# A change to a kernel

A Trainium2 kernel in raw Bass. Each change is traced through the code before it is run; then its result is given, and at the end why.

## The inputs

From the reference program:

~~~python
D_MODEL = 1024
BATCH = 1
SEQ = 512
DEPTH = 1
DEC_BATCH = 1
DEC_SEQ = 2048
PAST_LEN = 128
D_PLE = 256
RW_HEADS = 8
RW_HEAD_DIM = 64
RW_WIDTH = RW_HEADS * RW_HEAD_DIM
W_LORA = 64
A_LORA = 64
RW_CONV_COLS = 3 * RW_WIDTH + 2 * W_LORA + A_LORA
DA_HEADS = 4
DA_QK_DIM = 64
DA_V_DIM = 2 * DA_QK_DIM
DA_WIDTH = DA_HEADS * DA_V_DIM
MIX_WIDTH = RW_WIDTH + DA_WIDTH
IN_COLS = RW_CONV_COLS + RW_WIDTH + 4 * DA_WIDTH
CONV_WIDTH = 3
Q_BLOCK = 128
NORM_EPS = 1e-6
LN_X_EPS = 64e-5
KK_EPS = 1e-12
ALIBI_MAX_BIAS = 8.0
kernel_name = 'hybrid_rwkv7_diffattn_encoder'
_drawn_inputs = setup_inputs
def setup_inputs(seed: int = 0) -> dict:
    key = jax.random.key(seed)
    ks = jax.random.split(key, 32)
    f32 = jnp.float32
    def nrm(k, shape, s):
        return s * jax.random.normal(k, shape, f32)
    return {
        'x_prompt': nrm(ks[0], (BATCH, SEQ, D_MODEL), 1.0),
        'x_sample': nrm(ks[1], (DEC_BATCH, DEC_SEQ, D_MODEL), 1.0),
        'p_prompt': nrm(ks[2], (DEPTH, BATCH, SEQ, D_PLE), 1.0),
        'p_sample': nrm(ks[3], (DEPTH, DEC_BATCH, DEC_SEQ, D_PLE), 1.0),
        'norm_pre': 1.0 + nrm(ks[4], (DEPTH, D_MODEL), 0.05),
        'w_in': nrm(ks[5], (DEPTH, D_MODEL, IN_COLS), D_MODEL ** -0.5),
        'w_out': nrm(ks[6], (DEPTH, MIX_WIDTH, D_MODEL), MIX_WIDTH ** -0.5),
        'rw_conv_w': jnp.array([0.25, 1.0, 0.25], f32)[None, :, None]
                     + nrm(ks[7], (DEPTH, CONV_WIDTH, RW_CONV_COLS), 0.05),
        'rw_conv_b': nrm(ks[8], (DEPTH, RW_CONV_COLS), 0.01),
        'rw_w0': nrm(ks[9], (DEPTH, 2, RW_WIDTH), 1.0) - 0.5,
        'rw_w_up': nrm(ks[10], (DEPTH, 2, W_LORA, RW_WIDTH), 0.5 * W_LORA ** -0.5),
        'rw_a0': nrm(ks[11], (DEPTH, RW_WIDTH), 0.1),
        'rw_a_up': nrm(ks[12], (DEPTH, A_LORA, RW_WIDTH), 0.5 * A_LORA ** -0.5),
        'rw_k_k': 0.85 + nrm(ks[13], (DEPTH, RW_WIDTH), 0.05),
        'rw_k_a': 1.0 + nrm(ks[14], (DEPTH, RW_WIDTH), 0.05),
        'rw_r_k': nrm(ks[15], (DEPTH, RW_HEADS, RW_HEAD_DIM), 0.1),
        'rw_ln_g': 1.0 + nrm(ks[16], (DEPTH, RW_WIDTH), 0.05),
        'rw_ln_b': nrm(ks[17], (DEPTH, RW_WIDTH), 0.01),
        'da_q_norm': 1.0 + nrm(ks[18], (DEPTH, 2, DA_QK_DIM), 0.05),
        'da_k_norm': 1.0 + nrm(ks[19], (DEPTH, 2, DA_QK_DIM), 0.05),
        'da_lambda': nrm(ks[20], (DEPTH, 4, DA_QK_DIM), 0.1),
        'da_subln': 1.0 + nrm(ks[21], (DEPTH, DA_V_DIM), 0.05),
        'ple_proj': nrm(ks[22], (DEPTH, D_PLE, D_MODEL), D_PLE ** -0.5),
        'ple_norm': 1.0 + nrm(ks[23], (DEPTH, D_MODEL), 0.05),
        'ple_gate_w': nrm(ks[24], (DEPTH, D_MODEL, D_MODEL), D_MODEL ** -0.5),
        'ple_gate_b': nrm(ks[25], (DEPTH, D_MODEL), 0.01),
    }
def setup_inputs(seed=0):
    import zlib
    import numpy as np
    out = dict(_drawn_inputs(seed))
    spreads = {}
    factors = {'rw_conv_b': 8.0,
     'rw_a0': 3.01,
     'rw_k_k': 43.654,
     'rw_ln_g': 3.323,
     'rw_ln_b': 35.426,
     'da_q_norm': 4.342,
     'da_k_norm': 4.274,
     'da_subln': 4.184,
     'ple_norm': 2.705,
     'ple_gate_b': 35.044}
    for name, (base, spread) in spreads.items():
        noise = np.random.default_rng([zlib.crc32(name.encode()), seed]).standard_normal(out[name].shape)
        drawn = base * np.exp(spread * noise) if base else spread * noise
        out[name] = __import__('jax').numpy.asarray(drawn.astype(out[name].dtype))
    for name, factor in factors.items():
        out[name] = (out[name] * factor).astype(out[name].dtype)
    return out
~~~

## The kernel

This version passes the check below. Parts that the changes do not touch are left out, as marked.

~~~python
import concourse.bass as bass
from concourse import mybir
from contextlib import ExitStack
F32 = mybir.dt.float32
ALU = mybir.AluOpType
ACT = mybir.ActivationFunctionType
AX = mybir.AxisListType
D_MODEL = 1024
D_PLE = 256
RW_HEADS, RW_DIM = 8, 64
RW_WIDTH = RW_HEADS * RW_DIM
LORA = 64
CONV_COLS = 3 * RW_WIDTH + 3 * LORA
DA_HEADS, DA_DIM = 4, 64
DA_WIDTH = DA_HEADS * 2 * DA_DIM
IN_COLS = CONV_COLS + RW_WIDTH + 4 * DA_WIDTH
P = 128
# ... lines 18 to 23 left out
class Phase:
# ... lines 25 to 33 left out
    def sb(self, name, shape):
        return self.ctx.enter_context(self.nc.sbuf_tensor(f"{self.name}_{name}", shape, F32))
    def banks(self, name, n):
        return [self.ctx.enter_context(self.nc.psum_tensor(f"{self.name}_{name}{i}", [P, 512], F32)) for i in range(n)]
# ... lines 38 to 52 left out
def vector_table(nc, rows, psum, eng_dma, sem, conv_w, conv_b, w0, a0, k_k, k_a, r_k):
    n = 0
    def load(dst, src):
        nonlocal n
        eng_dma.dma_start(dst, src).then_inc(sem, 16)
        n += 1
    full = CONV_COLS // P
    for i in range(4):
        v = conv_b[0] if i == 3 else conv_w[0, i]
        load(rows[14 * i:14 * i + full, :], v[0:full * P].rearrange("(m p) -> m p", p=P))
        load(rows[14 * i + full:14 * i + full + 1, 0:CONV_COLS - full * P], v[full * P:CONV_COLS].unsqueeze(0))
    load(rows[T_W0:T_W0 + 8, :], w0[0].rearrange("d (g p) -> (d g) p", p=P))
    for at, v in ((T_A0, a0[0]), (T_KK, k_k[0]), (T_KA, k_a[0])):
        load(rows[at:at + 4, :], v.rearrange("(g p) -> g p", p=P))
    load(rows[T_RK:T_RK + 4, :], r_k[0].rearrange("(g h) c -> g (h c)", h=2))
    return n
def conv_phase(nc, pack_room, corner_room, w, x_pair, qk_first, u_room, early, tokens, sequences, x_d, norm_pre, w_in, ident_d, uT_d, packs, ablk, w_up, a_up, vectors, table, full):
# ... lines 70 to 73 left out
    NK = NB * G
# ... lines 75 to 77 left out
    with Phase(nc, "cv") as ph:
# ... lines 79 to 84 left out
        rows = ph.sb("rows", [T_END, P])
# ... lines 86 to 89 left out
        ident = ph.sb("ident", [P, P])
# ... lines 91 to 128 left out
        R, V = 0, 1
# ... lines 130 to 133 left out
        def products(engine, k, d, signal):
# ... lines 135 to 138 left out
            for at, v, e in ((a_at, a[:, A, :, :], up[:, :, d, prev:prev + P]), (b_at, a[:, BV, :, :], dn[:, :, d, cur:cur + P]),
                             (r_at, c[:, R, :, :], up[:, :, d, cur:cur + P]), (b_at + P, a[:, K, :, :], dn[:, :, d, cur:cur + P])):
# ... lines 141 to 157 left out
        def _(sp):
# ... lines 159 to 163 left out
            sp.dma_start(ident[:, :], ident_d).then_inc(s["const"], 16)
# ... lines 165 to 173 left out
            assert vector_table(nc, rows, None, sp, s["tab"], *vectors) == 13
# ... lines 175 to 190 left out
            def store_corners(k):
                b, g = k // G, k % G
                sp.wait_ge(s["am_evac"], 2 * k + 2)
                for d in range(2):
                    for h in range(2):
                        src = ab[:, d, h, :, :] if k < NK - 1 else ab_last[:, d, h, :, :]
                        sp.dma_start(ab_v[g][d][h][b], src).then_inc(s["ab_stored"], 16)
# ... lines 198 to 233 left out
        def _(pool):
# ... lines 235 to 240 left out
            nc.gpsimd.memset(rows[:, :], 0.0).then_inc(s["cleared"], 1)
# ... lines 242 to 269 left out
        def _(act):
# ... lines 271 to 285 left out
            def first(dst, src, m, signal):
                r = LAST if m == 13 else P
                nc.scalar.activation(dst, src[0:r, 1:BT + 1], ACT.Identity, bias=table[0:r, T_BIAS + m:T_BIAS + m + 1],
# ... lines 289 to 301 left out
            def column(k, i):
# ... lines 303 to 313 left out
                dst = kc[k % 2][:, :] if i == 1 else vr[k % 3][:, V if i else R, :, :].rearrange("p q t -> p (q t)")
# ... lines 315 to 397 left out
        def _(dve):
# ... lines 399 to 424 left out
            def tap(src, dst, m, signal, rws=P):
                st.step(nc.vector.scalar_tensor_tensor(dst, src[0:rws, 0:BT], table[0:rws, T_CONV + m:T_CONV + m + 1], dst, ALU.mult, ALU.add))
                st.settle()
                nc.vector.scalar_tensor_tensor(dst, src[0:rws, 2:BT + 2], table[0:rws, T_CONV + 28 + m:T_CONV + 29 + m],
# ... lines 429 to 433 left out
            def taps(k, i):
                dve.wait_ge(s["first"], 3 * k + i + 1)
                dst = kc[k % 2][:, :] if i == 1 else vr[k % 3][:, V if i else R, :, :].rearrange("p q t -> p (q t)")
# ... lines 437 to 458 left out
            def pack(k):
                g = k % G
                a, r = ak[k % 2], vr[k % 3][:, R, :, :]
# ... lines 462 to 540 left out
        def _(pe):
            def x_turn(c, grp):
# ... lines 543 to 553 left out
                for j in range(4):
                    col = 4 * grp + j
                    last = nc.tensor.transpose(turns[:, j * P:(j + 1) * P], x_of[c][:, col * P:(col + 1) * P], ident[:, :])
# ... lines 557 to 583 left out
            def logits(k):
                c = slice(k % G * P, k % G * P + P)
# ... lines 586 to 591 left out
            def rates(k):
                c = slice(k % G * P, k % G * P + P)
# ... lines 594 to 606 left out
            def corners(k):
# ... lines 608 to 615 left out
                for d in range(2):
                    a_at, b_at = PK_AR + 256 * d + P * A_SLOT[d], PK_BK + 256 * d
                    rows_at, cols_at = (b_at, a_at) if d == 0 else (a_at, b_at)
                    for q in range(NQ):
                        for i in range(2):
                            for h in range(2):
                                hs = slice(64 * h, 64 * h + 64)
# ... lines 623 to 643 left out
            if NE:
                pe.wait_ge(s["xn"], 2)
                for j in range(KC):
                    last = nc.tensor.transpose(lg[0][:, j * NE:(j + 1) * NE], edge_x[0:NE, j * P:(j + 1) * P], ident[0:NE, 0:NE])
# ... lines 648 to 658 left out
            nc.tensor.transpose(stb[:, 0:T_END], rows[:, :], ident[0:T_END, 0:T_END]).then_inc(s["tr_ready"], 1)
# ... lines 660 to 689 left out
def rest_phase(nc, following, room, w_in_place, first_u, qk, u_room, early, late, tokens, uT_d, w_in, q_gain, k_gain, ident_d, q_kT, v_tok, gates, ablk, tblk, nblk):
# ... lines 691 to 693 left out
    B = 64
    SHORT = 9
    with Phase(nc, "rs") as ph:
# ... lines 697 to 704 left out
        ident = ph.sb("ident", [P, P])
# ... lines 706 to 711 left out
        tr = ph.banks("tr", 2)
# ... lines 713 to 740 left out
        def _(sp):
# ... lines 742 to 759 left out
            def store_solved(j):
                sp.wait_ge(s["turned"], 4 * j + 4)
                for d in range(2):
                    one, two = (tt[j % 2], al[j % 2]) if d == 0 else (al[j % 2], tt[j % 2])
                    lanes = slice(64 * d, 64 * d + 64)
# ... lines 765 to 774 left out
            sp.dma_start(ident[:, :], ident_d).then_inc(s["const"], 16)
# ... lines 776 to 813 left out
        def _(act):
            def turned(t):
# ... lines 816 to 820 left out
                for h in range(DA_HEADS):
                    nc.scalar.activation(qk_out[t % 2][:, 0, h, :], tr[0][:, h * P:h * P + P], ACT.Identity, scale=gains[:, h:h + 1]).then_inc(s["tr_evac"], 1)
                act.wait_ge(s["tr_ready"], 2 * t + 2)
                nc.scalar.activation(qk_out[t % 2][:, 1, :, :].rearrange("p h t -> p (h t)"), tr[1][:, :], ACT.Identity, scale=gains[:, 4:5]).then_inc(s["tr_evac"], 1)
# ... lines 825 to 861 left out
            def turned_part(t, i):
                if t - 1 in finished:
                    j, rows = finished[t - 1], slice(B // 4 * i, B // 4 * i + B // 4)
                    if i == 0:
                        act.wait_ge(s["solved"], j + 1)
                    nc.scalar.copy(al[j % 2][:, rows, :], tt[j % 2][:, :, rows].rearrange("p j t -> p t j")).then_inc(s["turned"], 1)
# ... lines 868 to 942 left out
        def _(pe):
            def turn(t):
                pe.wait_ge(s["qkn"], 16 * t + 16)
                for i in range(2):
                    if t:
                        pe.wait_ge(s["tr_evac"], 5 * t - (1 - i))
                    for h in range(4):
                        last = nc.tensor.transpose(tr[i][:, h * P:(h + 1) * P], qk[t % 2][:, (4 * i + h) * P:(4 * i + h + 1) * P], ident[:, :])
                    last.then_inc(s["tr_ready"], 1)
            for n, (t, u) in enumerate(order):
                b, half = t // 2, slice(t % 2 * P, t % 2 * P + P)
# ... lines 954 to 977 left out
class UnitAhead:
    def __init__(self, nc, pack_room, mask_room, packs, tblk, nblk, ident_d):
# ... lines 980 to 986 left out
        self.ident = mask_room[:, 896:1024]
        self.s = {n: nc.alloc_semaphore(f"un_{n}") for n in ("in0", "in1", "in2", "st0", "st1", "st2", "ident", "masked", "zeroed")}
# ... lines 989 to 1007 left out
    def load_ident(self, sp):
        sp.dma_start(self.ident, self.ident_d).then_inc(self.s["ident"], 16)
    def load_pack(self, sp, n, pk):
        sp.dma_start(pk, self.packs[n]).then_inc(self.s[f"in{n % 3}"], 16)
    def load_solved(self, sp, n):
        for i in range(2):
            r = slice(64 * i, 64 * i + 64)
            sp.dma_start(self.tt[n % 3][r, :, 64 * i:64 * i + 64], self.t_v[self.lane(n)][i]).then_inc(self.s[f"st{n % 3}"], 16)
def unit_phase(nc, ahead, sequences, tokens, packs, tblk, nblk, carry, local, kept, ident_d, full, idle, late):
# ... lines 1017 to 1019 left out
    with Phase(nc, "un") as ph:
        ident, mask, tt = ahead.ident, ahead.mask, ahead.tt
# ... lines 1022 to 1037 left out
        tr = [wb, xq]
# ... lines 1039 to 1057 left out
        def carry_at(n, rows, d, first, last):
            if n < NCH:
                return carry_out[n % 2][rows, d, first:last]
            return kept[rows, n - NCH, d, first:last]
# ... lines 1062 to 1071 left out
        def halves(h):
            return slice(64 * h, 64 * h + 64), slice(64 - 64 * h, 128 - 64 * h)
# ... lines 1074 to 1153 left out
        def _(act):
            def own(n, h):
# ... lines 1156 to 1159 left out
                nc.scalar.copy(carry_at(n, hs, slice(0, 2), 192, 256), ob[h][hs, 384:512].rearrange("p (d c) -> p d c", d=2)).then_inc(s["own_evac"], 1)
# ... lines 1161 to 1170 left out
            def turned(n):
# ... lines 1172 to 1175 left out
                for h in range(2):
                    nc.scalar.copy(tk[n % 3][:, TK_HEAD[h]:TK_HEAD[h] + TK_ONE], tr[h][:, 0:TK_ONE]).then_inc(s["tk_evac"], 1)
# ... lines 1178 to 1207 left out
        def _(dve):
# ... lines 1209 to 1214 left out
            def solved(n):
                dve.wait_ge(s["q_ready"], 2 * (n + 1))
                for d in range(2):
                    r, c = slice(64 * d, 64 * d + 64), slice(64 - 64 * d, 128 - 64 * d)
# ... lines 1219 to 1256 left out
        def _(pe):
            pe.wait_ge(s["ident"], 16)
            mm = nc.tensor.matmul
            def turned(n):
# ... lines 1261 to 1267 left out
                for h in range(2):
                    hs, ys = halves(h)
                    mm(tr[h][:, TK_BONUS:TK_BONUS + 2], p_[hs, PK_RKK:PK_RKK + P], pair[hs, :], start=True, stop=True)
                blocks = [PK_V] + [PK_AR + 256 * d + P * A_SLOT[d] for d in range(2)] + [PK_BK + 256 * (k % 2) + P * (k // 2) for k in range(4)]
                for k, at in enumerate(blocks):
                    for h in range(2):
                        hs, ys = halves(h)
                        last = nc.tensor.transpose(tr[h][:, 64 * k:64 * k + 64], p_[hs, at:at + P], ident[hs, hs])
# ... lines 1276 to 1292 left out
            def applied(n):
# ... lines 1294 to 1297 left out
                for d in range(2):
                    for h in range(2):
                        u = 2 * d + h
                        for c in range(2):
                            cs = slice(64 * c, 64 * c + 64)
# ... lines 1303 to 1305 left out
            def off_blocks(n):
# ... lines 1307 to 1312 left out
                for h in range(2):
                    for d in range(2):
                        e = slice(64 - 64 * d, 128 - 64 * d)
# ... lines 1316 to 1318 left out
            def inner(n):
# ... lines 1320 to 1323 left out
                for d in range(2):
                    for h in range(2):
                        for c in range(2):
                            cs = slice(64 * c, 64 * c + 64)
# ... lines 1328 to 1330 left out
            def joined(n):
# ... lines 1332 to 1335 left out
                for h in range(2):
                    for d in range(2):
                        r, e = slice(64 * d, 64 * d + 64), slice(64 - 64 * d, 128 - 64 * d)
# ... lines 1339 to 1394 left out
def chain_phase(nc, units, tokens, sequences, carry, local, kept, y, following, ident, ident_d):
    G = RW_WIDTH // P
    NCH = tokens // P
    with Phase(nc, "ch") as ph:
# ... lines 1399 to 1403 left out
        s = {n: ph.sem(n) for n in ("carry1", "carry2", "carry3", "h_ready", "h_evac", "y_ready", "y_evac", "first_stored", "ident")}
# ... lines 1405 to 1412 left out
        def carry_at(t, chunk, rows, d, g, a, b):
            if g == 0:
                return cb[t % 4][rows, d, a:b]
            return kept[rows, (g - 1) * NCH + chunk[d], d, a:b]
        @block.sync
        def _(sp):
# ... lines 1419 to 1423 left out
            sp.dma_start(ident[:, :], ident_d).then_inc(s["ident"], 16)
# ... lines 1425 to 1428 left out
            sp.wait_ge(s["ident"], 16)
# ... lines 1430 to 1469 left out
        def _(pe):
            for i, first, t, chunk, last in steps:
# ... lines 1472 to 1475 left out
                for d, g, h in units:
                    hs, u = slice(64 * h, 64 * h + 64), G * d + g
# ... lines 1478 to 1481 left out
                for d, g, h in units:
                    hs, ys = slice(64 * h, 64 * h + 64), slice(64 - 64 * h, 128 - 64 * h)
                    ins = nc.tensor.matmul(yb[2 * (t % 2) + d][ys, P * g:P * g + P], old[hs, G * d + g, :], carry_at(t, chunk, hs, d, g, 0, P), start=True, stop=True)
                ins.then_inc(s["y_ready"], 1)
class Ahead:
    def __init__(self, nc, ctx, name, first, count, q_kT, v_tok, last=False, spare=None):
        t0, S, HD = first * P, count * P, DA_HEADS
        self.nc, self.S = nc, S
        def room(n, used, least):
            return ctx.enter_context(nc.sbuf_tensor(f"{name}_{n}", [P, max(used, least) if last else used], F32))
        self.k_room, self.v_room = room("kT", HD * S, KC * D_MODEL), room("v", count * DA_WIDTH, KC * D_MODEL)
        self.q0_room, self.wide_room = room("qz0", HD * P, 0), room("wide", 2 * S - P, 3584)
        self.nd_room, self.sc_room = [spare[:, 2048 * i:2048 * i + 2048] for i in range(2)] if last else (None, None)
        self.kT = self.k_room[:, 0:HD * S].rearrange("p (h t) -> p h t", h=HD)
        self.v = self.v_room[:, 0:count * DA_WIDTH].rearrange("p (c n) -> p c n", n=DA_WIDTH)
        self.q0 = self.q0_room[:, :].rearrange("p (h t) -> p h t", h=HD)
        self.wide = self.wide_room[:, 0:2 * S - P]
        self.s = {n: nc.alloc_semaphore(f"{name}_{n}") for n in ("k0", "k1", "k2", "k3", "v0", "v1", "v2", "v3", "q0", "wide0", "wide1", "y_stored")}
        self.q_v = q_kT[0:DA_WIDTH, t0:t0 + S].rearrange("(h r) (c t) -> c r h t", r=P, t=P)
        self.k_v = q_kT[DA_WIDTH:2 * DA_WIDTH, t0:t0 + S].rearrange("(h r) t -> r h t", r=P)
        self.v_v = v_tok[t0:t0 + S].rearrange("(c p) n -> p c n", p=P)
# ... lines 1503 to 1509 left out
    def places(self):
        self.nc.gpsimd.iota(self.wide[:, :], pattern=[[-1, 2 * self.S - P]], base=self.S - P, channel_multiplier=1,
                            allow_small_or_imprecise_dtypes=True).then_inc(self.s["wide0"], 1)
    def distances(self, dve, part):
        width = (2 * self.S - P) // 8
        columns = self.wide[:, part * width:(part + 1) * width]
        dve.wait_ge(self.s["wide0"], 1)
        self.nc.vector.scalar_tensor_tensor(columns, columns, -1.0, columns, ALU.mult, ALU.min).then_inc(self.s["wide1"], 1)
class OutputAhead:
    def __init__(self, nc, ctx, idle, last, spare, y, o_tok, local, gates, rows, w_out):
        G = RW_WIDTH // P
        self.nc, self.last, self.G = nc, last, G
# ... lines 1522 to 1535 left out
        self.s = {n: nc.alloc_semaphore(f"fn_{n}") for n in ("in_y0", "in_o0", "in_y", "rows", "wo0", "wo1", "t_wo", "y_turned", "y_evac", "centred", "sq_o", "sum_o", "sq_y",
                                                             "var", "root", "mixed", "first_step")}
        ln_g_d, ln_b_d, subln_d = rows[0:3]
# ... lines 1539 to 1545 left out
    def load(self, sp):
        sp.dma_start(self.y0, self.y_from[0]).then_inc(self.s["in_y0"], 16)
        for dst, src in self.mixed_from:
            sp.dma_start(dst, src).then_inc(self.s["in_o0"], 16)
        for dst, src in self.row_from:
            sp.dma_start(dst, src).then_inc(self.s["rows"], 16)
    def load_weights(self, sp, scored, before, per_head):
        sp.wait_ge(self.s["var"], 1)
        sp.dma_start(self.yb, self.y_from[1]).then_inc(self.s["in_y"], 16)
        for i in range(4):
            head = min(DA_HEADS - 1, (2048 * (i + 1) - 1) // self.last.S)
            sp.wait_ge(scored, before + per_head * (head + 1))
            sp.dma_start(self.wo[:, 2 * i:2 * i + 2, :], self.w_from[:, 2 * i:2 * i + 2, :]).then_inc(self.s[f"wo{i // 2}"], 16)
    def landed(self, sp):
        for n, count in (("in_y0", 16), ("in_o0", 80), ("in_y", 16), ("rows", 48), ("wo0", 32), ("wo1", 32)):
            sp.wait_ge(self.s[n], count)
    def turn(self, pe, banks, ident):
        pe.wait_ge(self.s["in_y0"], 16)
        for i in range(2):
            for k in range(self.G):
                last = self.nc.tensor.transpose(banks[i][:, k * P:(k + 1) * P], self.y0[:, i, k * P:(k + 1) * P], ident[:, :])
# ... lines 1567 to 1584 left out
    def vector_part(self, dve, steps, part, turned, all_turned):
# ... lines 1586 to 1615 left out
        if part == 6:
            dve.wait_ge(s["rows"], 48)
# ... lines 1618 to 1627 left out
        if part == 10:
            steps.step(tt(os_, os_, self.subln[:, :].unsqueeze(1).broadcast_to([P, 8, P]), ALU.mult))
        if part == 11:
            steps.settle()
            steps.step(tt(y, y, both(self.ln_b[:, :]), ALU.add))
        if part == 12:
            steps.step(tt(o, o, self.gt[1], ALU.mult))
        if part == 13:
            steps.settle()
            steps.step(tt(y, y, self.bonus[:, :, :, :].rearrange("p c g d -> p c (g d)"), ALU.add))
        t1, t2, t4 = self.wt
        def quarter(i, j):
            return self.wo[:, 4 * i:4 * i + 4, 512 * j:512 * j + 512]
        if part == 14:
            steps.settle()
            self.nc.vector.scalar_tensor_tensor(y, y, 0.5, self.gt[0], ALU.mult, ALU.mult).then_inc(s["mixed"], 1)
            dve.wait_ge(s["wo0"], 32)
            tt(t1, quarter(0, 1), quarter(0, 0), ALU.subtract).then_inc(s["t_wo"], 1)
        if part == 15:
            dve.wait_ge(s["t_wo"], 1)
            dve.wait_ge(s["wo1"], 32)
            tt(t2, quarter(1, 1), t1, ALU.subtract).then_inc(s["t_wo"], 1)
            tt(quarter(0, 1), quarter(1, 1), quarter(0, 1), ALU.subtract).then_inc(s["t_wo"], 1)
            dve.wait_ge(turned, all_turned)
            dve.wait_ge(s["t_wo"], 2)
            tt(t4, quarter(1, 0), t2, ALU.subtract).then_inc(s["t_wo"], 1)
def attention_phase(nc, name, first, count, q_kT, o_tok, lam_d, ident, here, following, output):
    S = count * P
    W = min(S, 1024)
    NG = S // W
    PIECES = W // 512
    GP = 2 * NG * PIECES
    R = max(1, S // 1024)
    BR = count // R
    t0 = first * P
    HD = DA_HEADS
    LAST = count * HD
    SHARED = 1024 if R == 2 else S
    with Phase(nc, name) as ph:
        kT, v, wide = here.kT, here.v, here.wide
        qz = [here.q0, ph.sb("qz1", [P, HD, P])]
        sc0 = [here.sc_room if output else ph.sb("sca0", [P, S])] + [ph.sb(f"sca{i}", [P, S]) for i in range(1, 4)]
        sc1 = [ph.sb(f"scb{i}", [P, S]) for i in range(2)]
        attT = [ph.sb(f"attT{i}", [P, count, P]) for i in range(2)]
        o = [ph.sb(f"o{i}", [P, DA_WIDTH]) for i in range(2)]
        mx = ph.sb("mx", [P, 2, 2])
        o2 = ph.sb("o2", [P, 2, P])
        nm = ph.sb("nm", [P, 2, 2])
        rs = ph.sb("rs", [P, 2, 2])
        ri = ph.sb("ri", [P, HD, 2])
        cf = ph.sb("cf", [P, 2])
        lv = ph.sb("lv", [P, 4, DA_DIM])
        ls = ph.sb("ls", [P, 4])
        nlam = ph.sb("nlam", [P, 1])
        gb = [ph.ctx.enter_context(nc.psum_tensor(f"{name}_g{i}", [P, W], F32)) for i in range(2)]
        tb = ph.banks("tb", 2)
        pb = ph.banks("pb", 2)
        s = {n: ph.sem(n) for n in (
            "const", "lam", "lam_exp", "q1", "sc_ready", "red", "exp_done", "half_evac", "att_step", "att_done", "att_pool",
            "tp_ready", "tp_evac", "pv_ready", "pv_evac", "o_done", "stored0", "stored1")}
        s.update(here.s)
        ph.sems.extend(here.s.values())
        block = ph.ctx.enter_context(nc.Block())
        q_v = here.q_v
        o_v = o_tok[t0:t0 + S].rearrange("(c p) n -> c p n", p=P)
        lower, upper = slice(0, 64), slice(64, 128)
        def scores_of(g, m):
            return sc0[g % HD] if m == 0 else sc1[g % 2]
        def reduced(g, k, piece, m):
            return GP * g + 2 * (PIECES * k + piece) + m + 1
        @block.sync
        def _(sp):
            sp.dma_start(lv[:, :, :].rearrange("p a d -> p (a d)"), lam_d.rearrange("o a d -> o (a d)").broadcast_to([P, 4 * DA_DIM])).then_inc(s["const"], 16)
            def load_q(n):
                sp.dma_start(qz[n % 2][:, :, :], q_v[n]).then_inc(s[f"q{n % 2}"], 16)
            load_q(1)
            if following:
                sp.wait_ge(s["y_stored"], 16 * following.S // P)
            if output:
                output.load(sp)
            for n in range(count):
                if n + 2 < count:
                    sp.wait_ge(s["sc_ready"], reduced(HD * n + HD - 1, NG - 1, PIECES - 1, 1))
                    load_q(n + 2)
                if following:
                    following.load(sp, n)
                if output and n + 1 == count:
                    output.load_weights(sp, s["sc_ready"], n * (4 * GP), GP)
                sp.wait_ge(s["o_done"], HD * n + HD)
                sp.dma_start(o_v[n], o[n % 2][:, :]).then_inc(s[f"stored{n % 2}"], 16)
            for par in range(2):
                sp.wait_ge(s[f"stored{par}"], count * 8)
            if output:
                output.landed(sp)
        @block.gpsimd
        def _(pool):
            if following:
                pool.wait_ge(s["y_stored"], 16 * following.S // P)
                following.places()
            def combine_end(g):
                i, h = g % 2, g % HD
                pool.wait_ge(s["att_step"], 2 * g + 2)
                pool.wait_ge(s["att_done"], g + 1)
                nc.gpsimd.tensor_scalar(sc1[i][:, SHARED:S], sc1[i][:, SHARED:S], cf[:, i:i + 1], 1.0, ALU.mult, ALU.mult).then_inc(s["att_pool"], 1)
                pool.wait_ge(s["att_pool"], 2 * g + 1)
                nc.gpsimd.tensor_tensor(sc0[h][:, SHARED:S], sc0[h][:, SHARED:S], sc1[i][:, SHARED:S], ALU.add).then_inc(s["att_pool"], 1)
            def summed(g):
                n, h = g // HD, g % HD
                cols = o[n % 2][:, h * P:(h + 1) * P]
                pool.wait_ge(s["pv_evac"], g + 1)
                pool.wait_ge(s["half_evac"], g + 1)
                nc.gpsimd.tensor_tensor(cols, cols, o2[:, g % 2, :], ALU.add).then_inc(s["o_done"], 1)
            for g in range(LAST + 2):
                if g < LAST and SHARED < S:
                    combine_end(g)
                if g >= 2:
                    summed(g - 2)
        @block.scalar
        def _(act):
            def exp(g, m):
                act.wait_ge(s["red"], reduced(g, NG - 1, PIECES - 1, m))
                t = scores_of(g, m)
                nc.scalar.activation(t[:, 0:S], t[:, 0:S], ACT.Exp, bias=nm[:, g % 2, m:m + 1], scale=-1.0,
                                     accum_out=rs[:, g % 2, m:m + 1]).then_inc(s["exp_done"], 1)
            def turned(g, r):
                if g >= 2 and r == 0:
                    act.wait_ge(s["pv_ready"], g - 1)
                act.wait_ge(s["tp_ready"], R * g + r + 1)
                for i, half in enumerate((lower, upper)):
                    nc.scalar.copy(attT[g % 2][:, BR * r:BR * r + BR, half],
                                   tb[i][:, 0:64 * BR].rearrange("p (c q) -> p c q", q=64)).then_inc(s["tp_evac"], 1)
            def scaled(g):
                n, h = g // HD, g % HD
                act.wait_ge(s["pv_ready"], g + 1)
                if n >= 2 and h == 0:
                    act.wait_ge(s[f"stored{n % 2}"], 16 * (n // 2))
                nc.scalar.activation(o[n % 2][:, h * P:(h + 1) * P], pb[0][:, 0:P], ACT.Copy, scale=ri[:, h, 0:1]).then_inc(s["pv_evac"], 1)
            exp(0, 0)
            exp(0, 1)
            act.wait_ge(s["lam"], 3)
            nc.scalar.activation(ls[:, 2:4], ls[:, 0:2], ACT.Exp).then_inc(s["lam_exp"], 1)
            exp(1, 0)
            exp(1, 1)
            for g in range(LAST):
                n, h = g // HD, g % HD
                for r in range(R):
                    turned(g, r)
                if g + 2 < LAST:
                    exp(g + 2, 0)
                if g:
                    scaled(g - 1)
                if g + 2 < LAST:
                    exp(g + 2, 1)
                if output and n >= count - 4:
                    output.scalar_part(act, (n - count + 4) * HD + h, tb)
            scaled(LAST - 1)
        @block.vector
        def _(dve):
            first_steps = Steps(dve, output.s["first_step"], 0) if output else None
            def reduce(g, k):
                n, h = g // HD, g % HD
                away = (count - 1 - n) * P
                if k == 0:
                    if g >= 2:
                        dve.wait_ge(s["att_done"], g - 1)
                        if SHARED < S:
                            dve.wait_ge(s["att_pool"], 2 * (g - 1))
                    if g == 0:
                        dve.wait_ge(s["wide1"], 8)
                    if g >= HD:
                        dve.wait_ge(s["tp_ready"], R * (g - HD + 1))
                for i in range(PIECES):
                    at, last = k * W + 512 * i, k == NG - 1 and i == PIECES - 1
                    for m in range(2):
                        dve.wait_ge(s["sc_ready"], reduced(g, k, i, m))
                        if k or i:
                            dve.wait_ge(s["red"], reduced(g, k, i, m) - 2)
                        elif g >= 2:
                            dve.wait_ge(s["exp_done"], 2 * (g - 2) + m + 1)
                        nc.vector.tensor_tensor_reduce(out=scores_of(g, m)[:, at:at + 512], in0=gb[m][:, 512 * i:512 * i + 512],
                                                       in1=wide[:, away + at:away + at + 512], scale=-SLOPES[h],
                                                       scalar=mx[:, g % 2, m:m + 1] if k or i else 3e38, op0=ALU.add, op1=ALU.min,
                                                       accum_out=(nm if last else mx)[:, g % 2, m:m + 1]).then_inc(s["red"], 1)
            def combine(g, r):
                i, h = g % 2, g % HD
                if r == 0:
                    dve.wait_ge(s["exp_done"], 2 * g + 2)
                    nc.vector.reciprocal(ri[:, h, :], rs[:, i, :]).then_inc(s["att_step"], 1)
                    dve.wait_ge(s["att_step"], 2 * g + 1)
                    nc.vector.scalar_tensor_tensor(cf[:, i:i + 1], rs[:, i, 0:1], ri[:, h, 1:2], nlam[:, :], ALU.mult, ALU.mult).then_inc(s["att_step"], 1)
                    dve.wait_ge(s["att_step"], 2 * g + 2)
                part = slice(BR * P * r, BR * P * r + BR * P)
                nc.vector.scalar_tensor_tensor(sc0[h][:, part], sc1[i][:, part], cf[:, i:i + 1], sc0[h][:, part], ALU.mult, ALU.add).then_inc(s["att_done"], 1)
            def joined(g):
                dve.wait_ge(s["pv_ready"], g + 1)
                if g >= 2:
                    dve.wait_ge(s["o_done"], g - 1)
                nc.vector.tensor_scalar(o2[:, g % 2, :], pb[1][:, 0:P], ri[:, g % HD, 0:1], None, ALU.mult).then_inc(s["half_evac"], 1)
            for g in range(2):
                for k in range(NG):
                    reduce(g, k)
            dve.wait_ge(s["const"], 16)
            nc.vector.tensor_tensor(lv[:, 0:4:2, :], lv[:, 0:4:2, :], lv[:, 1:4:2, :], ALU.mult).then_inc(s["lam"], 1)
            dve.wait_ge(s["lam"], 1)
            nc.vector.tensor_reduce(ls[:, 0:2], lv[:, 0:4:2, :], AX.X, ALU.add).then_inc(s["lam"], 1)
            dve.wait_ge(s["lam"], 2)
            dve.sem_inc(s["lam"], 1)
            dve.wait_ge(s["lam_exp"], 1)
            nc.vector.tensor_tensor(nlam[:, :], ls[:, 3:4], ls[:, 2:3], ALU.subtract).then_inc(s["lam"], 1)
            dve.wait_ge(s["lam"], 4)
            nc.vector.tensor_scalar(nlam[:, :], nlam[:, :], -LAM_INIT, None, ALU.add).then_inc(s["lam"], 1)
            dve.wait_ge(s["lam"], 5)
            combine(0, 0)
            for g in range(LAST):
                n, h = g // HD, g % HD
                more, two = g + 1 < LAST, g + 2 < LAST
                if two:
                    reduce(g + 2, 0)
                if more:
                    combine(g + 1, 0)
                if two and NG == 2:
                    reduce(g + 2, 1)
                if g:
                    joined(g - 1)
                if following and n >= count - 2:
                    following.distances(dve, (n - count + 2) * HD + h)
                if output and n >= count - 4:
                    output.vector_part(dve, first_steps, (n - count + 4) * HD + h, s["tp_ready"], R * (HD * n + 1))
            joined(LAST - 1)
        @block.tensor
        def _(pe):
            def scores(g, k):
                n, h = g // HD, g % HD
                if k == 0:
                    if h == 0:
                        pe.wait_ge(s[f"q{n % 2}"], 16 * (n // 2) + 16)
                    if n == 0:
                        pe.wait_ge(s[f"k{h}"], 16)
                for c in range(W // 512):
                    at = k * W + c * 512
                    for m, rows in enumerate((lower, upper)):
                        if k:
                            pe.wait_ge(s["red"], reduced(g, 0, c, m))
                        elif g:
                            pe.wait_ge(s["red"], reduced(g - 1, NG - 1, c, m))
                        nc.tensor.matmul(gb[m][:, c * 512:(c + 1) * 512], qz[n % 2][rows, h, :], kT[rows, h, at:at + 512], start=True, stop=True).then_inc(s["sc_ready"], 1)
            def turn(g, r):
                if r == 0:
                    pe.wait_ge(s["att_done"], g + 1)
                else:
                    pe.wait_ge(s["att_pool"], 2 * g + 2)
                if R * g + r:
                    pe.wait_ge(s["tp_evac"], 2 * (R * g + r))
                for c in range(BR):
                    at = (BR * r + c) * P
                    for i, rows in enumerate((lower, upper)):
                        last = nc.tensor.transpose(tb[i][:, 64 * c:64 * c + 64], sc0[g % HD][rows, at:at + P], ident[rows, rows])
                last.then_inc(s["tp_ready"], 1)
            def values(g, r):
                h = g % HD
                if r == 0:
                    pe.wait_ge(s["tp_evac"], 2 * R * (g + 1))
                    if g:
                        pe.wait_ge(s["pv_evac"], g)
                        pe.wait_ge(s["half_evac"], g)
                    if g < HD:
                        pe.wait_ge(s[f"v{h}"], 16)
                for c in range(BR * r, BR * r + BR):
                    for i, rows in enumerate((lower, upper)):
                        last = nc.tensor.matmul(pb[i][:, 0:P], attT[g % 2][rows, c, :], v[rows, c, h * P:(h + 1) * P], start=(c == 0), stop=(c == count - 1))
                if r == R - 1:
                    last.then_inc(s["pv_ready"], 1)
            for g in range(2):
                for k in range(NG):
                    scores(g, k)
            scores(2, 0)
            for g in range(LAST):
                n, h = g // HD, g % HD
                if output and n == count - 4 and h == 1:
                    pe.wait_ge(output.s["y_evac"], 2)
                turn(g, 0)
                if g:
                    values(g - 1, 0)
                if g + 2 < LAST and NG == 2:
                    scores(g + 2, 1)
                if R == 2:
                    turn(g, 1)
# ... lines 1915 to 1918 left out
                if output and n == count - 4 and h == 0:
                    pe.wait_ge(s["tp_evac"], 2 * R * (g + 1))
                    output.turn(pe, tb, ident)
            for r in range(R):
                values(LAST - 1, r)
def output_phase(nc, tokens, x_d, p_d, y, local, gates, o_tok, h_d, out_d, w_out, ple_proj, gate_w, rows, ident, here):
# ... lines 1925 to 1928 left out
    ple_norm_d, gate_b_d = rows[3:5]
# ... lines 1930 to 1932 left out
    with Phase(nc, "fn") as ph:
# ... lines 1934 to 1945 left out
        tr = ph.banks("tr", 2)
# ... lines 1947 to 1961 left out
        def cols(j):
            return slice(HALF * j, HALF * j + HALF)
# ... lines 1964 to 1974 left out
        def _(sp):
# ... lines 1976 to 2001 left out
            for m in range(NP):
# ... lines 2003 to 2014 left out
                if m == NP - 1:
                    sp.wait_ge(s["tr1_ready"], 3 * NP)
                    for dst, src in ((ple_norm, ple_norm_d), (gate_b, gate_b_d)):
                        sp.dma_start(dst, src.broadcast_to([P, D_MODEL])).then_inc(s["late_rows"], 16)
# ... lines 2019 to 2032 left out
        def _(pool):
# ... lines 2034 to 2039 left out
            def add_m1(g):
                pool.wait_ge(s["m1_copied"], g + 1)
                for i, j in ((0, 1), (1, 1), (1, 0)):
                    if g < NP:
                        if (i, j) == (0, 1):
                            pool.wait_ge(s[f"x_in{g % 3}"], 16 * (g // 3) + 16)
                        dst = src = xh[g % 3][:, i, cols(j)]
                    else:
# ... lines 2048 to 2052 left out
                        dst, src = zz[:, i, cols(j)], gate_b[:, cols(j)]
                    nc.gpsimd.tensor_tensor(dst, src, m1[g % 2][:, :], ALU.add).then_inc(s["m1_added"], 1)
# ... lines 2055 to 2060 left out
        def _(act):
            def y_evac(m):
                act.wait_ge(s["mixed"], m)
                for i in range(2):
                    act.wait_ge(s[f"tr{i}_ready"], 3 * m + 1)
                    nc.scalar.copy(yy[:, i, :].rearrange("p (g h c) -> p g h c", g=G, h=2)[:, :, ::-1, :],
                                   tr[i][:, :].rearrange("p (g h c) -> p g h c", g=G, h=2)).then_inc(s[f"tr{i}_free"], 1)
# ... lines 2068 to 2080 left out
            def left(g, what):
                bank, at = (1, bank1(g, 0 if what == A12 else 1)) if what != A11 else (0, bank0(g, 0))
                act.wait_ge(s[f"tr{bank}_ready"], at + 1)
                nc.scalar.copy(ops[g % 2][:, what, :, :].rearrange("p k t -> p (k t)"), tr[bank][:, :]).then_inc(s["op_act"], 1)
                act.wait_ge(s["op_act"], 3 * g + 1 + (A11, A12, A22).index(what))
                act.sem_inc(s[f"tr{bank}_free"], 1)
            def p_evac(m):
# ... lines 2088 to 2090 left out
                nc.scalar.copy(pT[:, :, :, :].rearrange("p c k t -> p (c k t)"), tr[0][:, :]).then_inc(s["pt_done"], 1)
# ... lines 2092 to 2096 left out
            def e_squares(m):
                for n, bank in enumerate((*acc_banks[1], acc_banks[0][2])):
# ... lines 2099 to 2103 left out
                    nc.scalar.activation(ejunk[:, :], bank[:, :], ACT.Square, accum_out=es[:, n:n + 1]).then_inc(s["e_sq"], 1)
# ... lines 2105 to 2107 left out
            for i in range(2):
                act.sem_inc(s[f"tr{i}_free"], 1)
# ... lines 2110 to 2141 left out
        def _(dve):
# ... lines 2143 to 2181 left out
            def left(g):
                a = ops[g % 2]
                turned = tr[0][:, :].rearrange("p (k t) -> p k t", k=Q)
# ... lines 2185 to 2191 left out
            def add(g, n):
                i, j, bank, after = ((0, 1, 1, 2), (1, 1, 2, 3), (0, 0, 0, 4), (1, 1, 1, 5), (0, 1, 2, 6), (1, 0, 1, 7))[n]
# ... lines 2194 to 2203 left out
                src = gate_b[:, cols(j)] if n == 2 and g >= NP else dst
                tt(dst, banks(g)[bank][:, :], src, ALU.add).then_inc(s["acc"], 1)
            def e_norm(m):
# ... lines 2207 to 2213 left out
                for n, bank in enumerate((*acc_banks[1], acc_banks[0][2])):
                    i, j = n // 2, n % 2
                    stt(en[:, i, cols(j)], bank[:, :], es[:, 8 + i:9 + i], ple_norm[:, cols(j)], ALU.mult, ALU.mult).then_inc(s["en_done"], 1)
# ... lines 2217 to 2236 left out
                more = g + 1 < NP
                if more:
                    mix_stats(g + 1)
                add(g, 0)
                if more:
                    mix_scale(g + 1)
                add(g, 1)
                if more:
                    mix_shift(g + 1)
                add(g, 2)
                if more:
                    mix_close(g + 1)
                else:
                    gate_sums(0)
                add(g, 3)
                add(g, 4)
                left(g + 1)
                add(g, 5)
            gate_sums(1)
            for m in range(NP):
                if m:
                    close(m - 1, 1)
                e_norm(m)
                for n in range(5):
                    add(NP + m, n)
                if m + 1 < NP:
                    left(NP + m + 1)
                close(m, 0)
                add(NP + m, 5)
            close(NP - 1, 1)
        @block.tensor
        def _(pe):
            def turn(bank, use, sources):
                if use:
                    pe.wait_ge(s[f"tr{bank}_free"], use)
                for k, src in enumerate(sources):
                    last = nc.tensor.transpose(tr[bank][:, k * P:(k + 1) * P], src, ident[:, :])
                last.then_inc(s[f"tr{bank}_ready"], 1)
            def chunks(t, tile, first, count):
                return [t[:, tile, k * P:(k + 1) * P] for k in range(first, first + count)]
            def turn_y(m):
                pe.wait_ge(s["in_y"], 16 * m)
                for i in range(2):
                    turn(i, 3 * m, chunks(yb, i, 0, Q))
            def turn_left(g, tile):
                if g < NP:
                    pe.wait_ge(s["mixed"], g + 1)
                else:
                    pe.wait_ge(s[f"x_in{g % 3}"], 16 * (g // 3) + 16)
                for i in range(2):
                    half = chunks((mix if g else here.mix0)[:, i, :, :], tile, 0, Q) if g < NP else chunks(xh[g % 3], tile, Q * i, Q)
                    turn(i, bank1(g, tile) if i else bank0(g, tile), half)
            def turn_p(m):
                pe.wait_ge(s["p_in"], 16 * m + 16)
                turn(0, bank0_p(m), [*chunks(p, 0, 0, 2), *chunks(p, 1, 0, 2)])
            def weights(g, what):
                w, signal = (wo, "t_wo") if g < NP else (wg, "t_wg")
                if g in (0, NP):
                    if what in (1, 2, 3):
                        if g:
                            pe.wait_ge(s["wg"], 16)
                        else:
                            pe.wait_ge(s["wo0" if what == 1 else "wo1"], 32)
                    else:
                        pe.wait_ge(s[signal], {5: 1, 6: 2, 7: 3, 4: 4}[what])
                return {1: quarter(w, 0, 0), 2: quarter(w, 1, 0), 3: quarter(w, 1, 1), 7: quarter(w, 0, 1),
                        4: wt[T4], 5: wt[T1], 6: wt[T2]}[what]
            def product(g, what, part=range(Q)):
                bank, fresh, nth = {1: (0, True, 1), 6: (1, True, 2), 5: (2, True, 3), 2: (0, False, 4), 7: (1, False, 5), 3: (2, False, 6), 4: (1, False, 7)}[what]
                back = g - 2 if g < NP else (NP - 2 if g == NP else g - 1)
                a, rhs = {1: A11, 2: A12, 3: S4, 4: A22, 5: S1, 6: S2, 7: S3}[what], weights(g, what)
                if part[0] == 0:
                    if fresh and back >= 0:
                        pe.wait_ge(s["acc"], 6 * back + {1: 3, 6: 6, 5: 5}[what])
# ... lines 2311 to 2322 left out
                for k in part:
                    last = nc.tensor.matmul(banks(g)[bank][:, :], ops[g % 2][:, a, k, :], rhs[:, k, :], start=(fresh and k == 0), stop=(k == Q - 1), skip_group_check=True)
                if part[-1] == Q - 1:
                    last.then_inc(s["prod"], 1)
            def e_product(m):
# ... lines 2328 to 2334 left out
                for n, bank in enumerate((*acc_banks[1], acc_banks[0][2])):
                    for k in range(2):
                        last = nc.tensor.matmul(bank[:, :], pT[:, n // 2, k, :], wp[:, k, cols(n % 2)], start=(k == 0), stop=(k == 1))
                    if n % 2:
                        last.then_inc(s["e_mm"], 1)
            for i in range(2):
                pe.sem_inc(s[f"tr{i}_ready"], 1)
# ... lines 2342 to 2361 left out
PARAMS = ["x", "p", "norm_pre", "w_in", "w_out", "rw_conv_w", "rw_conv_b", "rw_w0", "rw_w_up", "rw_a0", "rw_a_up", "rw_k_k",
          "rw_k_a", "rw_r_k", "rw_ln_g", "rw_ln_b", "da_q_norm", "da_k_norm", "da_lambda", "da_subln", "ple_proj", "ple_norm",
          "ple_gate_w", "ple_gate_b", "ident"]
def hybrid_encoder(nc, a, out, sequences):
# ... lines 2366 to 2383 left out
    with ExitStack() as ctx:
# ... lines 2385 to 2387 left out
        units = UnitAhead(nc, pack_room, corner_room, packs, tblk, nblk, a["ident"])
# ... lines 2389 to 2395 left out
        conv_phase(nc, pack_room, corner_room, w, x_pair, qk_first, u_room, early, tokens, sequences, a["x"], a["norm_pre"], a["w_in"][0], a["ident"], uT_d, packs, ablk, a["rw_w_up"], a["rw_a_up"],
                   [a[n] for n in ("rw_conv_w", "rw_conv_b", "rw_w0", "rw_a0", "rw_k_k", "rw_k_a", "rw_r_k")], table, full)
        rest_phase(nc, units, pack_room, w, x_pair, qk_first, u_room, early, late, tokens, uT_d, a["w_in"][0], a["da_q_norm"], a["da_k_norm"], a["ident"], q_kT, v_tok, gates, ablk, tblk, nblk)
        stage.close()
        ident = ctx.enter_context(nc.sbuf_tensor("ident", [P, P], F32))
        ahead = Ahead(nc, ctx, "at0", *sequences[0], q_kT, v_tok)
        with ExitStack() as pair:
            kept = pair.enter_context(nc.sbuf_tensor("kept", [P, NI - tokens // P, 2, 256], F32))
            unit_phase(nc, units, sequences, tokens, packs, tblk, nblk, carry, local, kept, a["ident"], full, ahead, late)
            chain_phase(nc, units, tokens, sequences, carry, local, kept, y, ahead, ident, a["ident"])
        rows = [a[n] for n in ("rw_ln_g", "rw_ln_b", "da_subln", "ple_norm", "ple_gate_b")]
        final = Ahead(nc, ctx, "at1", *sequences[1], q_kT, v_tok, last=True, spare=pack_room)
        output = OutputAhead(nc, ctx, ahead, final, corner_room, y, o_tok, local, gates, rows, a["w_out"][0])
        attention_phase(nc, "at0", *sequences[0], q_kT, o_tok, a["da_lambda"], ident, ahead, final, None)
        attention_phase(nc, "at1", *sequences[1], q_kT, o_tok, a["da_lambda"], ident, final, None, output)
        output_phase(nc, tokens, a["x"], a["p"], y, local, gates, o_tok, h_tok, out, a["w_out"][0], a["ple_proj"][0], a["ple_gate_w"][0],
                     rows, ident, output)
def kernel(**inputs):
# ... lines 2414 to 2421 left out
    arrays["ident"] = np.eye(P, dtype=np.float32)
# ... lines 2423 to 2430 left out
~~~

## The check

Each version is built for the chip and then run in the instruction-level simulator with its race detector on. The run must end, and the outputs must be finite and agree with the reference within bounds. A version can fail by a data race, a semaphore race, a deadlock, NaN or inf, wrong values, a read of memory that it has not written, or a refusal by the build. The simulator fills memory that was never written with NaN and refuses most reads of bytes that still belong to an earlier tile.

## Change 1, to the kernel above

~~~diff
--- before.py
+++ after.py
@@ -2270,8 +2270,10 @@
                 if use:
                     pe.wait_ge(s[f"tr{bank}_free"], use)
                 for k, src in enumerate(sources):
-                    last = nc.tensor.transpose(tr[bank][:, k * P:(k + 1) * P], src, ident[:, :])
-                last.then_inc(s[f"tr{bank}_ready"], 1)
+                    for rows in (slice(0, 64), slice(64, 128)):
+                        last = nc.tensor.transpose(tr[bank][:, k * P + rows.start:k * P + rows.stop], src[rows, :], ident[rows, rows])
+                        if k == len(sources) - 1:
+                            last.then_inc(s[f"tr{bank}_ready"], 1)
             def chunks(t, tile, first, count):
                 return [t[:, tile, k * P:(k + 1) * P] for k in range(first, first + count)]
             def turn_y(m):
~~~

### Trace

1. The single hunk is in `turn` of `output_phase`.
   - Each [128,128] transpose into `tr[bank]` becomes two. Each takes 64 partitions of `src` with `ident[rows, rows]` and writes 64 columns.
   - The increment of `tr{bank}_ready` moves inside the row loop, guarded by `k == len(sources) - 1`.
   - `tr_free`, the sources and the callers `turn_y`, `turn_left` and `turn_p` are untouched.

2. Shapes and values. `src[rows, :]` is [64,128], `ident[rows, rows]` is a 64x64 diagonal block, so it is an identity, and the output is [128,64]. For k=0 the columns are 0:64 and 64:128; for k=3 they are 384:448 and 448:512. Together the pieces equal the old transpose. Operand partitions start at 0 or 64 and agree between data and identity. `unit_phase` already issues the form `p_[hs, at:at + P]` with `ident[hs, hs]`. The operand form closes as legal, and every byte of the bank is still written.

3. Does the bank tolerate both halves? Rows 0:64 and 64:128 occupy different row groups of the array. The Trainium skill's PSUM page says that TensorE writes from different row tiles into one bank may not happen at the same time and that software must order them; it records error 1004 or wrong sums. Here both halves go to one `tr[bank]`, all 128 output partitions, back to back, with no wait between. By contrast `turn` in `attention_phase` sends `lower` to `tb[0]` and `upper` to `tb[1]`, and `unit_phase` uses `tr[h]` per half. This is a PSUM bank conflict, present from the first k of the first call.

4. How many increments does one call give? At k=3 the guard holds for both row slices, so `then_inc(..., 1)` runs twice. Before the change one call gave 1. `turn_p` also has four sources (2 + 2), so it gives 2 as well.

5. What do the waiters count? `pe.sem_inc(s[f"tr{i}_ready"], 1)` stands for the turn of y for m=0, and `y_evac(m)` waits for `3 * m + 1`. Use numbers u go with a ready wait of u+1, as in `turn(i, 3 * m, ...)` and `left` with `at + 1`. The count starts at 1. The first in-phase turn on a bank has use 1, and its reader waits for 2.

6. First trip by hand. The transpose of rows 0:64 at k=3 completes: ready = 2. The reader, such as ScalarE in `left(g, what)`, passes `wait_ge(..., at + 1)` and copies `tr[bank][:, :]`, all 512 columns. The transpose of rows 64:128 at k=3 still writes columns 448:512, and its increment to 3 is awaited by nobody for this read. TensorE finishing in program order does not help, because the released engine starts on the earlier increment. The read and the write are unordered, in the same bank and at the same bytes.

7. Middle trip. After use 1 ready is 3, so the reader of use 2 (wait 3) passes before that turn begins. After use 2 ready is 5, and `y_evac(1)`, waiting for 4, passes before `turn_y(1)` is ordered with it. Its copy can take the previous turn's contents and then raises `tr{i}_free`, which lets PE go ahead early. The lag grows with each use, so stale values would follow if the run went that far.

8. Could this hang instead? Every ready wait is `wait_ge`, and the count only rises faster. `sp.wait_ge(s["tr1_ready"], 3 * NP)` is met sooner, never later. `tr_free` still gets its increments from readers, whose ready waits all pass. No cycle appears on this evidence.

9. Is it a semaphore race? All increments of `tr{bank}_ready` come from the PE queue in order, the initial `sem_inc` included. The threshold 2 is met by one definite increment, merely the wrong one. The memory access is what lacks order.

10. Weighing. The certain fault is the early release in step 6: on the first turn of each bank the final 64 columns are written without order against the reader. The row-tile conflict of step 3 is met even earlier and falls in the same class. Wrong values would be a later consequence. The forecast is a data race reported in `output_phase` on `tr[bank]`.

Verdict before the run: it fails with a data race (chance of passing: 2 in 100).

### Result

The version failed with a data race.

~~~text
PsumBankConflict: PSUM bank conflict (core 0): PE WRITE(fn_tr0) and the earlier PE WRITE(fn_tr0) both use PSUM bank 0, partitions 0-31, and nothing orders them: the earlier instruction is PE instruction #14274 and engine PE is only synchronized with PE instructions through #14273. PSUM collision: two Tensor Engine matmuls from different row tiles (stationary operands at SBUF partitions 0 and 64, tiling mode 64x128) write the same PSUM bank quadrant (partitions 0-127 and 0-127) without ordering. The PE array runs different row tiles of one tiling mode concurrently; on trn2 this is NRT error 1004 (PSUM_COLLISION) at 4 or more fp32 columns per matmul and silently wrong sums at 1-2 columns.
Prior Instruction I-35896 :  PE Matmult wait:S[fn_tr0_free]>=1 out=[dt.float32@fn_tr0_set:[[512, 128], [1, 64]]] in=[dt.float32@ident_set:[[128, 64], [1, 64]], dt.float32@at0_kT_set:[[2048, 64], [1, 128]]] start_tensor_calc=True stop_tensor_calc=True is_transpose=True tile_size=(64, 128) tile_position=(0, 0) 
Current Instruction I-35897 :  PE Matmult out=[dt.float32@fn_tr0_set+64:[[512, 128], [1, 64]]] in=[dt.float32@ident_set+8256:[[128, 64], [1, 64]], dt.float32@at0_kT_set+131072:[[2048, 64], [1, 128]]] start_tensor_calc=True stop_tensor_calc=True is_transpose=True tile_size=(64, 128) tile_position=(64, 0) 
~~~

## Trying a fix

Step 3 found it: I-35896 at tile position (0, 0) and I-35897 at (64, 0) both write `fn_tr0`, PSUM bank 0, unordered. The halves need a completion wait between them; readers need one whole bank, so splitting banks fails. Step 6's early increment must go too.

~~~diff
--- before.py
+++ after.py
@@ -1535,5 +1535,5 @@
             ("bonus", [P, 2, G, P]), ("ln_g", [P, 512]), ("ln_b", [P, 512]), ("subln", [P, P]))]
         self.s = {n: nc.alloc_semaphore(f"fn_{n}") for n in ("in_y0", "in_o0", "in_y", "rows", "wo0", "wo1", "t_wo", "y_turned", "y_evac", "centred", "sq_o", "sum_o", "sq_y",
-                                                             "var", "root", "mixed", "first_step")}
+                                                             "var", "root", "mixed", "first_step", "lower_turned")}
         ln_g_d, ln_b_d, subln_d = rows[0:3]
         bonus_v = local.rearrange("(g c) p k n -> c k p g n", g=G)
@@ -2267,12 +2267,17 @@
         @block.tensor
         def _(pe):
+            lower_turns = 0
             def turn(bank, use, sources):
+                nonlocal lower_turns
                 if use:
                     pe.wait_ge(s[f"tr{bank}_free"], use)
-                for k, src in enumerate(sources):
-                    for rows in (slice(0, 64), slice(64, 128)):
+                for rows in (slice(0, 64), slice(64, 128)):
+                    for k, src in enumerate(sources):
                         last = nc.tensor.transpose(tr[bank][:, k * P + rows.start:k * P + rows.stop], src[rows, :], ident[rows, rows])
-                        if k == len(sources) - 1:
-                            last.then_inc(s[f"tr{bank}_ready"], 1)
+                    if rows.start == 0:
+                        last.then_inc(here.s["lower_turned"], 1)
+                        lower_turns += 1
+                        pe.wait_ge(here.s["lower_turned"], lower_turns)
+                last.then_inc(s[f"tr{bank}_ready"], 1)
             def chunks(t, tile, first, count):
                 return [t[:, tile, k * P:(k + 1) * P] for k in range(first, first + count)]
~~~

All lower pieces complete before the first upper piece starts, and the reader's `tr{bank}_free` increment separates the upper pieces from the bank's next turn. One ready increment per turn restores the thresholds. The new semaphore is raised once per turn by PE, which then waits, so no count runs ahead and no cycle forms. The remaining risk is one more semaphore and a conflict resting on left-out lines; both look small. Chance of passing: 88 in 100.

The patched version passed the check.

The patched version passes, so the regrouped loops, the added wait and the single `tr{bank}_ready` increment per turn together satisfy the check; it was not run on a chip. The patch cures the fault and keeps both 64-row pieces. Within a turn the lower and upper pieces now run one after the other, as writes from different row tiles of one tiling mode into one bank and quadrant require. The wait and the moved increment were not run separately, so neither is proven alone.

## Why change 1 failed

The deciding rule is in the message and on the Trainium skill's PSUM page: writes from different row tiles of one tiling mode into the same bank and quadrant need software ordering, and queue order does not supply it. Before the change, one transpose with `ident[:, :]` spanned all 128 rows, so no second row tile existed. A chip would be harmed: message and page both give error 1004 for pieces this wide.

The trace in hindsight. The forecast was right. Step 3 decided it. Step 10 leads with the early release of step 6, but the message reports the row-tile conflict of step 3. Steps 4 to 7 found a second fault, two increments per call, and their arithmetic holds. Its effect was never seen alone, because the failing run stopped at the first conflict and the patched version removes both faults. The value k=3 for Q sources rests on the left-out Q; only `turn_p` prints its four chunks. Step 8's finding of no hang was not tested on the changed version, since its run stopped early.

To carry over. When a matmul or transpose is split over its input partitions, check whether the pieces, now on different row tiles, write the same PSUM bank and quadrant with no wait between them, even at disjoint columns. Recount the semaphore increments per call too.
